# A change to a kernel

A Trainium2 kernel in Tile. Each change is traced through the code before it is run; then its result is given, and at the end why.

## The inputs

From the reference program:

~~~python
D_MODEL = 1024
BATCH = 1
SEQ = 512
DEPTH = 2
CHUNK = 64
Q_BLOCK = 128
MEM_LEN = 256
N_MIXERS = 2
ROPE_THETA = 500000.0
LN_EPS = 1e-5
DEEPNORM_ALPHA = (2.0 * DEPTH) ** 0.25
DEEPNORM_BETA = (8.0 * DEPTH) ** -0.25
DIFF_HEADS = 8
DIFF_HEAD_DIM = 64
DIFF_ROPE_DIM = DIFF_HEAD_DIM // 4
MLA_HEADS = 8
MLA_Q_RANK = 256
MLA_KV_RANK = 256
MLA_ROPE_DIM = 32
MLA_NOPE_DIM = 96
MLA_V_DIM = 128
IDX_HEADS = 16
IDX_DIM = 64
IDX_ROPE_DIM = IDX_DIM // 4
IDX_TOPK_MAX = 256
MEM_HEADS = 4
MEM_HEAD_DIM = D_MODEL // MEM_HEADS
N_GROUPS = 4
EXPERTS_PER_GROUP = 4
N_EXPERTS = N_GROUPS * EXPERTS_PER_GROUP
EXPERT_TOP_K = 2
EXPERT_FF = 512
N_DIFF_LAYERS = (DEPTH + 1) // 2
N_DSA_LAYERS = DEPTH // 2
kernel_name = "hybrid_diff_dsa_hmoe_deepnorm_encoder"
~~~

The reference program's inputs, by name, type and shape:

~~~text
x: float32 [1, 512, 1024]
mem: float32 [1, 256, 1024]
positions: int32 [1, 512]
a_w_in: float32 [1, 1024, 3072]
a_lambda: float32 [1, 4, 64]
a_subln_g: float32 [1, 128]
a_w_out: float32 [1, 1024, 1024]
b_w_in: float32 [1, 1024, 624]
b_q_norm_g: float32 [1, 256]
b_kv_norm_g: float32 [1, 256]
b_w_uq: float32 [1, 256, 1024]
b_w_qidx: float32 [1, 256, 1024]
b_w_uk: float32 [1, 8, 256, 96]
b_w_uv: float32 [1, 8, 256, 128]
b_w_out: float32 [1, 1024, 1024]
mem_w_kv: float32 [1024, 2048]
xa_w_q: float32 [2, 1024, 1024]
xa_w_out: float32 [2, 1024, 1024]
moe_w_group: float32 [2, 1024, 4]
moe_b_group: float32 [2, 4]
moe_w_expert: float32 [2, 1024, 16]
moe_b_expert: float32 [2, 16]
moe_w_gate: float32 [2, 16, 1024, 512]
moe_w_up: float32 [2, 16, 1024, 512]
moe_w_down: float32 [2, 16, 512, 1024]
ln_g: float32 [2, 3, 1024]
ln_b: float32 [2, 3, 1024]
~~~

## The kernel

This version passes the check below. Parts that the changes do not touch are left out, as marked.

~~~python
import math
import re
from contextlib import ExitStack
import numpy as np
import concourse.bass as bass
import concourse.tile as tile
from concourse import mybir
from concourse._compat import with_exitstack
from concourse.masks import make_identity
F32 = mybir.dt.float32
F32R = mybir.dt.float32r
F16 = mybir.dt.float16
BF16 = mybir.dt.bfloat16
I32 = mybir.dt.int32
AF = mybir.ActivationFunctionType
ALU = mybir.AluOpType
AX = mybir.AxisListType
ENG = mybir.EngineType
P = 128
D = 1024
S = 512
NT = S // P
MEM = 256
NE = 16
CHUNK = 64
EPS = 1e-5
ALPHA = (2.0 * 2) ** 0.25
NEG = -1.0e30
TOPK = 128
CAP = 128
NONE = 600
BIG = 4096.0
NX = 6
S0 = 2
DBL = (5, 11)
HP = 400
FILL = [["q2"], ["v1", "q3"], ["q4"], ["v2", "q5"], ["m0", "q6"], ["v3", "q7"], ["m1", "m2"], ["m3"]]
NFIRST = 3
RING = 7
EX = 8
XN = 57
DSA0 = ("P0", "P1", "F0 P2", "F1 P3")
DSA = ("F2 q0 F3 q1 s0 s1 q2 s2 q3 s3 u0 u1 u2 u3 "
       "k0 k1 k2 k3 k4 k5 k6 k7 v0 v1 v2 v3 x1 a0 x2 a1 x3 a2 a3")
LNS = 768
TG = 2
TLNS = 1024
TMAN = {mybir.EngineType.DVE}
SCT = 4
WB = 6
RB = 3
TWO_PI = 2.0 * math.pi
# ... lines 53 to 55 left out
RMAGIC = 1.5 * 2.0 ** 23
PI_IN = 3.1415925
IF_ENG = [ENG.PE, ENG.DVE, ENG.Activation, ENG.Pool, ENG.SP]
@with_exitstack
def encoder(ctx: ExitStack, tc: tile.TileContext, I, out):
    nc = tc.nc
    const = ctx.enter_context(tc.tile_pool(name="const", bufs=1))
    sb = ctx.enter_context(tc.tile_pool(name="sb", bufs=2))
    ps = ctx.enter_context(tc.tile_pool(name="ps", bufs=2, space=bass.MemoryType.PSUM))
    dr = ctx.enter_context(tc.tile_pool(name="dr", bufs=1, space=bass.MemoryType.DRAM))
    def mm(name):
        return ps.tile([P, 512], F32, tag="mm", name=name, bufs=2)
    def tp(name):
        return ps.tile([P, 512], F32, tag="tp", name=name, bufs=2)
    def sc2(name):
        return ps.tile([P, 1024], F32, tag="sc", name=name, bufs=2)
    BUFS = dict(a=3, b=2, c=2, d=2, e=2, f=2, g=2)
    def t4(tag, name, shape=None, dtype=F32):
        return sb.tile(shape or [P, 1024], dtype, tag=tag, name=name, bufs=BUFS[tag])
    def t2(tag, name, shape=None, dtype=F32):
        return sb.tile(shape or [P, 512], dtype, tag=tag, name=name, bufs=BUFS[tag])
    def act8(name, shape, dtype=F32R):
        return sb.tile(shape, dtype, tag="act", name=name, bufs=8)
    def w8(name, shape, dtype=F32R):
        return sb.tile(shape, dtype, tag="W", name=name, bufs=WB)
    def r8(name, shape):
        return sb.tile(shape, F32, tag="R", name=name, bufs=RB)
    class Tall:
        def __init__(self, name, dtype=F32R):
            self.t = [act8(f"{name}{q}", [P, 4, S], dtype) for q in range(2)]
        def __call__(self, k, c=slice(0, S)):
            return self.t[k // 4][:, k % 4, c]
    def small(name, shape, dtype=F32, bufs=2):
        return sb.tile(shape, dtype, tag="_" + re.sub(r"\d+", "", name), name=name, bufs=bufs)
    ctx.enter_context(tc.manual_schedule(engines={ENG.SP, ENG.Pool}))
    ident = const.tile([P, P], F32, name="ident")
    make_identity(nc, ident)
    junk = const.tile([P, 1024], BF16, name="junk")
    iota = sb.tile([P, P], F32, tag="e", name="iotaw", bufs=BUFS["e"])
    nc.gpsimd.iota(iota, pattern=[[1, P]], base=0, channel_multiplier=0, allow_small_or_imprecise_dtypes=True)
    iota16 = const.tile([P, P], F16, name="iota16")
    nc.vector.tensor_copy(iota16, iota)
    pidx = const.tile([P, 1], F32, name="pidx")
    nc.gpsimd.iota(pidx, pattern=[[0, 1]], base=0, channel_multiplier=1, allow_small_or_imprecise_dtypes=True)
    tokm = const.tile([P, NT], F16, name="tokm")
    tokf = const.tile([P, NT], F32, name="tokf")
# ... lines 102 to 104 left out
    tokp = const.tile([P, NT, 3], F32, name="tokp")
# ... lines 106 to 109 left out
    iotab = const.tile([P, P], F32, name="iotab")
    nc.vector.tensor_scalar(iotab, iota, BIG, None, op0=ALU.add)
    tri = const.tile([P, P], BF16, name="tri")
    nc.vector.tensor_scalar(tri, iota, pidx, None, op0=ALU.is_gt)
    iota_w = iota
    iota = const.tile([P, NE], F32, name="iota")
    nc.vector.tensor_copy(iota, iota_w[:, 0:NE])
    ones_b = const.tile([P, P], BF16, name="ones_b")
    nc.vector.memset(ones_b, 1.0)
    mrow = const.tile([1, P], BF16, name="mrow")
    nc.vector.memset(mrow[:, 0:CHUNK], NEG)
    nc.vector.memset(mrow[:, CHUNK:P], 0.0)
    mcol = const.tile([1, P], BF16, name="mcol")
    nc.vector.memset(mcol[:, 0:CHUNK], 0.0)
    nc.vector.memset(mcol[:, CHUNK:P], 1.0)
    posi = const.tile([P, NT], I32, name="posi")
    nc.gpsimd.dma_start(posi, I["positions"].rearrange("o (t p) -> p (o t)", p=P))
    CS = const.tile([P, NT, 32], F32, name="CS")
    SN = const.tile([P, NT, 32], F32, name="SN")
    CSD = const.tile([P, NT, 16], F32, name="CSD")
    SND = const.tile([P, NT, 16], F32, name="SND")
    def rope_tables():
        fr = const.tile([P, 16], F32, name="fr")
# ... lines 133 to 135 left out
        posf = const.tile([P, NT], F32, name="posf")
# ... lines 137 to 157 left out
    def rsqrt(x, n, name, mul, add):
# ... lines 159 to 173 left out
        return y
    def wsplit(raw, hi, lo, scale=None, chunks=1):
        if scale is None:
            n = raw.shape[1] // chunks
            for c in (slice(j * n, j * n + n) for j in range(chunks)):
                nc.scalar.activation(hi[:, c], raw[:, c], AF.Copy)
                nc.vector.tensor_tensor(lo[:, c], raw[:, c], hi[:, c].bitcast(F32), op=ALU.subtract)
        else:
            for k in range(raw.shape[1]):
                nc.scalar.activation(hi[:, k], raw[:, k], AF.Copy, scale=scale(k))
                nc.vector.scalar_tensor_tensor(lo[:, k], raw[:, k], scale(k), hi[:, k].bitcast(F32),
                                               op0=ALU.mult, op1=ALU.subtract)
        return hi, lo
    class Stream:
        def __init__(self):
            self.units, self.raw, self.n = [], {}, 0
        def add(self, name, src, shape=(P, 8, 256), scale=None, alloc=w8, depth=RB):
            loads = src if callable(src) else (lambda raw: [(raw, src)])
            self.units.append((name, loads, list(shape), scale, alloc, depth))
        def ahead(self, depth, q=nc.sync):
            for m in range(self.n, min(self.n + depth, len(self.units))):
                if m not in self.raw:
                    nm, loads, shape, _, alloc, _ = self.units[m]
                    self.raw[m] = r8(f"{nm}r", shape)
                    for sl, src in loads(self.raw[m]):
                        q.dma_start(sl, src)
        def get(self, name, chunks=1):
            n = self.n
            nm, _, shape, scale, alloc, depth = self.units[n]
            assert nm == name, (nm, name)
            self.ahead(1)
            W = wsplit(self.raw[n], alloc(name + "h", shape), alloc(name + "l", shape), scale, chunks)
            self.n += 1
            self.ahead(depth)
            return W
    U = Stream()
    def ts(t):
        return slice(t * P, (t + 1) * P)
    def mm3(o, terms):
        n = len(terms)
        for i, (lh, ll, rh, rl) in enumerate(terms):
            nc.tensor.matmul(o, lh, rh, start=i == 0, stop=False)
            nc.tensor.matmul(o, lh, rl, start=False, stop=False)
            nc.tensor.matmul(o, ll, rh, start=False, stop=i == n - 1)
    def split_evac(hi, lo, src):
        nc.scalar.activation(hi, src, AF.Copy)
        nc.vector.tensor_sub(lo, src, hi.bitcast(F32))
    def to_T(src, hT, t, name, halves=False):
        if halves:
            pts = [mm(f"{name}{q}") for q in range(2)]
# ... lines 224 to 237 left out
    def rope(dst, src, cs, sn, n, half, name):
        c = cs.unsqueeze(1).to_broadcast([P, n, 2 * half])
        t1 = small("rpa", [P, n, 2 * half], bufs=1)
        t2 = small("rpb", [P, n, 2 * half], bufs=1)
        nc.vector.tensor_tensor(t1, src, c, op=ALU.mult)
        nc.vector.tensor_tensor(t2[:, :, 0:half], src[:, :, half:],
                                sn[:, 0:half].unsqueeze(1).to_broadcast([P, n, half]), op=ALU.mult)
        nc.vector.tensor_tensor(t2[:, :, half:], src[:, :, 0:half],
                                sn[:, half:].unsqueeze(1).to_broadcast([P, n, half]), op=ALU.mult)
        nc.vector.tensor_tensor(dst, t1, t2, op=ALU.add)
    def load_gb(i, j, q=nc.gpsimd):
        g = t4("a", f"g{i}{j}")
        q.dma_start(g, I["ln_g"][i, j].partition_broadcast(P))
        b = t4("a", f"b{i}{j}")
        q.dma_start(b, I["ln_b"][i, j].partition_broadcast(P))
        return g, b
    def ln_stats(hx, sums, name, eps=EPS):
        nmu = small(name + "m", [P, 1])
        if len(sums) == 2:
            nc.vector.tensor_scalar(nmu, sums[0], sums[1], -1.0 / D, op0=ALU.add, op1=ALU.mult)
        else:
            nc.vector.tensor_scalar(nmu, sums[0], -1.0 / D, None, op0=ALU.mult)
        ss = small(name + "s", [P, 1])
        nc.scalar.activation(junk, hx, AF.Square, bias=nmu, accum_out=ss)
        return nmu, rsqrt(ss, 1, name, 1.0 / D, eps)
    def ln_scale(hx, nmu, gb):
        nc.vector.scalar_tensor_tensor(hx, hx, nmu, gb[0], op0=ALU.add, op1=ALU.mult)
    last_shift = [None]
    def ln_shift(hx, rstd, gb, n=LNS):
        c = slice(0, n)
        last = nc.vector.scalar_tensor_tensor(hx[:, c], hx[:, c], rstd, gb[1][:, c], op0=ALU.mult, op1=ALU.add)
        if n < D:
            c = slice(n, D)
            nc.gpsimd.tensor_scalar(hx[:, c], hx[:, c], rstd, None, op0=ALU.mult)
            nc.gpsimd.tensor_tensor(hx[:, c], hx[:, c], gb[1][:, c], op=ALU.add)
        last_shift[0] = last
    def out_proj(oT, src, ij, name, after, R=None, pre=None):
# ... lines 275 to 277 left out
        for hf in range(2):
            W = [U.get(f"{name}w{hf}{q}") for q in range(2)]
# ... lines 280 to 299 left out
    def reload(src, name, tags="abcd", q=nc.gpsimd, t0=0):
        hx = []
        for t, tag in enumerate(tags, t0):
            x = t4(tag, f"{name}{t}")
            q.dma_start(x, src[ts(t), :])
            hx.append(x)
        return hx
    def diff_attention(x_ap):
        w_in = I["a_w_in"][0]
        hT = (Tall("xTh"), Tall("xTl"))
# ... lines 310 to 325 left out
        nlam = const.tile([P, 1], F32, name="nlam")
# ... lines 327 to 333 left out
        def qk_proj(h):
            W = U.get(f"wqk{h}") if h else W0
# ... lines 336 to 368 left out
        def v_proj(g):
            W = U.get(f"wv{g}")
            vs[g] = t4("b", f"V{g}", [P, NT, 256])
            for th in range(2):
                pv = mm(f"pv{g}{th}")
                for u in range(2):
                    c = ts(2 * th + u)
                    mm3(pv[:, u * 256:(u + 1) * 256],
                        [(hT[0](k, c), hT[1](k, c), W[0][:, k, :], W[1][:, k, :]) for k in range(8)])
                nc.any.tensor_copy(vs[g][:, 2 * th:2 * th + 2, :], pv.rearrange("p (u n) -> p u n", u=2))
        def attend(h):
            V = vs[h // 2][:, :, ts(h % 2)]
            Q, K = qkT[h][:, 0], qkT[h][:, 1]
# ... lines 382 to 434 left out
    mk_d = dr.tile([4, P, 2, MEM], F32, name="mk_d")
    mv_d = dr.tile([4, P, 2, MEM], F32, name="mv_d")
    memT = []
    def mem_T():
        mh = w8("memTh", [P, 8, MEM])
        ml = w8("memTl", [P, 8, MEM])
        for u in range(2):
            mt = t4("d", f"mem{u}")
            nc.sync.dma_start(mt, I["mem"][0, u * P:(u + 1) * P, :])
            pt = sc2(f"mT{u}")
            for k in range(8):
                nc.tensor.transpose(pt[:, k * P:(k + 1) * P], mt[:, k * P:(k + 1) * P], ident)
            v = pt.rearrange("p (k n) -> p k n", k=8)
            split_evac(mh[:, :, ts(u)], ml[:, :, ts(u)], v)
        memT.extend([mh, ml])
    def mem_kv(h):
# ... lines 451 to 453 left out
        W = U.get(f"mwk{h}")
# ... lines 455 to 462 left out
        W = U.get(f"mwv{h}")
# ... lines 464 to 471 left out
    def mem_attention(i, hT):
        oT = (Tall(f"xoTh{i}"), Tall(f"xoTl{i}"))
        Qs = {}
        def q_proj(h):
            nm = f"{i}{h}"
            W = U.get(f"xwq{nm}")
            Q = Qs[h] = t4("a", f"xQ{nm}", [P, 2, S])
            o = [mm(f"xq{nm}{dt}") for dt in range(2)]
            for hf in range(2):
                c = slice(hf * 256, hf * 256 + 256)
                for dt in range(2):
                    mm3(o[dt][:, c], [(W[0][:, k, ts(dt)], W[1][:, k, ts(dt)], hT[0](k, c), hT[1](k, c))
                                      for k in range(8)])
            for dt in range(2):
                nc.any.tensor_copy(Q[:, dt, :], o[dt])
        def attend(h):
            nm = f"{i}{h}"
            Q = Qs[h]
# ... lines 490 to 528 left out
    h_d = dr.tile([S, D], F32, name="h_d")
    acc_d = dr.tile([S, D], F32, name="acc_d")
# ... lines 531 to 554 left out
        pt = tp(f"hTf{nm}")
# ... lines 556 to 569 left out
    def router_logits(R, t, stats):
        lg, rc = R["lg"][:, t, :], R["c"]
        nc.vector.scalar_tensor_tensor(lg, rc[:, 0:20], stats[0], lg, op0=ALU.mult, op1=ALU.add)
        nc.vector.tensor_tensor(lg, lg, R["lp"][:, 0:20], op=ALU.add)
        nc.vector.scalar_tensor_tensor(lg, lg, stats[1], rc[:, 20:40], op0=ALU.mult, op1=ALU.add)
    def router(i, R):
        lg = R["lg"]
        V = nc.vector
        n_ = [0]
        def T(shape, dtype=F32):
            n_[0] += 1
            if shape[1:] == [NT, NE] and dtype == F32:
                return sb.tile(shape, dtype, tag="rt", name=f"rt{i}_{n_[0]}", bufs=12)
            return sb.tile(shape, dtype, tag=f"rt{n_[0]}", name=f"rt{i}_{n_[0]}", bufs=1)
        def bc(x, n):
            return x.unsqueeze(2).to_broadcast([P, NT, n])
        def first(val, mx, n):
            m = T([P, NT, n])
            V.tensor_tensor(m, val, bc(mx, n), op=ALU.is_lt)
            V.scalar_tensor_tensor(m, m, 1000.0, iota[:, 0:n].unsqueeze(1).to_broadcast([P, NT, n]),
                                   op0=ALU.mult, op1=ALU.add)
            ix = T([P, NT])
            V.tensor_reduce(ix, m, axis=AX.X, op=ALU.min)
            oh = T([P, NT, n])
            V.tensor_tensor(oh, iota[:, 0:n].unsqueeze(1).to_broadcast([P, NT, n]), bc(ix, n), op=ALU.is_equal)
            return ix, oh
# ... lines 596 to 600 left out
        _, gsel = first(g, gm, 4)
# ... lines 602 to 614 left out
        sel = T([P, NT, 16])
        V.tensor_tensor(sel, oh1, oh2, op=ALU.add)
# ... lines 617 to 627 left out
        V.scalar_tensor_tensor(posm, pre, BIG, sel, op0=ALU.add, op1=ALU.mult)
# ... lines 629 to 707 left out
        V.tensor_reduce(xs, xm, axis=AX.X, op=ALU.add)
        V.tensor_scalar(xs, xs, float(NE - 1), None, op0=ALU.min)
        ex = T([P, NE])
        V.tensor_tensor(ex, exc, srv, op=ALU.subtract)
# ... lines 712 to 720 left out
    def expert_units(i, e):
        def w(nm):
            a = I["moe_w_" + nm][i]
            return a[e] if isinstance(e, int) else a[bass.ds(e, 1)].rearrange("o a b -> (o a) b")
        us = []
        for nm in ("gate", "up"):
            for kh in range(2):
                us.append((w(nm)[kh * 512:(kh + 1) * 512, :].rearrange("(k p) f -> p k f", p=P), [P, 4, 512]))
        for q in range(2):
            us.append((w("down")[q * 256:(q + 1) * 256, :].rearrange("(k p) f -> p k f", p=P), [P, 2, 1024]))
        return us
    last_ix = [None]
    def slot_tokens(pos, nm):
        o = tp(f"pi{nm}")
        for t in range(NT):
            oh = sb.tile([P, P], F16, tag="oh", name=f"oh{nm}{t}", bufs=2)
            nc.vector.tensor_scalar(oh, iota16, pos[:, t:t + 1], None, op0=ALU.is_equal)
            nc.tensor.matmul(o[:, 0:1], oh, tokm[:, t:t + 1], start=t == 0, stop=t == NT - 1)
        idx = small(f"ix{nm}", [P, 1], I32)
        last_ix[0] = nc.vector.tensor_scalar(idx, o[:, 0:1], float(NONE), None, op0=ALU.add)
        return idx
    def slot_rows(who, cv, e, base, nm):
        pw = small(f"pw{nm}", [P, NT, 8], bufs=3)
        pv = small(f"pv{nm}", [P, NT, 8], bufs=2)
        pb = small(f"pb{nm}", [P, NT, 6], BF16, bufs=3)
        for k, o in enumerate((pw, pv)):
            nc.vector.scalar_tensor_tensor(o, who[k].unsqueeze(2).to_broadcast([P, NT, 8]), e, cv[k],
                                           op0=ALU.is_equal, op1=ALU.mult)
# ... lines 749 to 751 left out
        for t in range(NT):
            oh.append(sb.tile([P, P], BF16, tag="ohf", name=f"oh{nm}{t}", bufs=4))
# ... lines 754 to 757 left out
        return pw, pb, oh
    def slot_sums(rows, nm):
        o = tp(f"pi{nm}")
        for t in range(NT):
            nc.tensor.matmul(o[:, 0:6], rows[2][t], rows[1][:, t, :], start=t == 0, stop=t == NT - 1)
        return o
    def slot_out(rows, o, nm):
        sw = small(f"sw{nm}", [P, 2], bufs=8)
        nc.vector.tensor_reduce(sw, o[:, 0:6].rearrange("p (a b) -> p a b", a=2), axis=AX.X, op=ALU.add)
        idx = small(f"sx{nm}", [P, 1], I32, bufs=8)
        nc.vector.tensor_scalar(idx, sw[:, 1:2], float(NONE), None, op0=ALU.add)
        return idx, sw[:, 0:1], rows[0]
    def slots(who, cv, e, base, nm):
        rows = slot_rows(who, cv, e, base, nm)
        return slot_out(rows, slot_sums(rows, nm), nm)
    def gather_begin(nm):
        x = t4("a", f"xg{nm}")
        nc.gpsimd.memset(x, 0.0)
        return x
    def gather(idx, x):
        nc.gpsimd.indirect_dma_start(out=x, out_offset=None, in_=h_d[:, :],
                                     in_offset=bass.IndirectOffsetOnAxis(ap=idx[:, 0:1], axis=0),
                                     bounds_check=S - 1, oob_is_err=False)
    def turn_mm(x, nm):
        pt = sc2(f"xgT{nm}")
        for k in range(8):
            nc.tensor.transpose(pt[:, ts(k)], x[:, ts(k)], ident)
        return pt.rearrange("p (k n) -> p k n", k=8)
    def turn_out(pt, nm, both=None):
        if both is None:
            both = (t4("b", f"xh{nm}", [P, 8, P], F32R), t4("c", f"xl{nm}", [P, 8, P], F32R))
        split_evac(both[0], both[1], pt)
        return both
    def ff_in(o, kh, xT, W):
        for k in range(4):
            a = 4 * kh + k
            for j, (l, r) in enumerate(((0, 0), (0, 1), (1, 0))):
                nc.tensor.matmul(o, xT[l][:, a, :], W[r][:, k, :], start=a == j == 0, stop=a == 7 and j == 2)
    def hid_T(hid, nm):
        pt = tp(f"hT{nm}")
        for f in range(4):
            nc.tensor.transpose(pt[:, ts(f)], hid[:, ts(f)], ident)
        return pt
    def hid_split(pt, nm, tag="e"):
        hs = [t2(tag, f"hs{v}{nm}", [P, 512], F32R) for v in "hl"]
        split_evac(hs[0], hs[1], pt)
        return hs
    def put_back(py, ix, sw, nm):
        y = t4("d", f"y{nm}")
        nc.scalar.activation(y, py, AF.Copy, scale=sw)
        nc.gpsimd.indirect_dma_start(out=acc_d[:, :], out_offset=bass.IndirectOffsetOnAxis(ap=ix[:, 0:1], axis=0),
                                     in_=y, in_offset=None, bounds_check=S - 1, oob_is_err=False,
                                     compute_op=ALU.add)
    def down_part(q, py, hs, Dq, halves=(0, 1)):
        for f in range(2):
            for n in halves:
                c = slice(n * 512, (n + 1) * 512)
                for k, (a, b) in enumerate(((0, 0), (0, 1), (1, 0))):
                    nc.tensor.matmul(py[:, c], hs[a][:, ts(2 * q + f)], Dq[b][:, f, c], start=q == f == k == 0,
                                     stop=q == f == 1 and k == 2)
    def moe_order():
        order = []
        for p in range(NE):
            down = [(p - 1, 4), (p - 1, 5)] if p else []
            into = [(p, j) for j in range(4)]
            order += into + down if p + 1 < NE else into[:2] + down + into[2:] + [(p, 4), (p, 5)]
        return order
    ORDER = moe_order()
    def ring_slot(n):
        return n if n < XN else n + 1
    PERM, XU = {}, {}
    def moe(i, R, before, after, first):
        rt = router(i, R)
        xg, xT = {}, {}
        blocks = {p: ([p, NE + DBL.index(p)] if p in DBL else [p]) for p in range(NE)}
        for v in range(2):
            xg[v] = gather_begin(f"{i}_{v}")
        posm = next(rt)
        SX = {}
        def rows(v):
            p = v if v < NE else DBL[v - NE]
            return slot_rows(who, cv, prm[:, p:p + 1], None if v < NE else float(CAP), f"{i}_{v}")
        def block(j):
            nm = f"{i}_x{j}"
            ix, sw, _ = slots(who, cv, xtra["e"][:, j:j + 1], xtra["b"][:, j:j + 1], nm)
            nc.gpsimd.memset(XG, 0.0)
            gather(ix, XG)
            turn_out(turn_mm(XG, nm), nm, XT)
            ev = nc.values_load(xtra["ei"][0:1, j:j + 1], engines=[ENG.SP], min_val=0, max_val=NE - 1)
            us = expert_units(i, ev)
            def W(q):
                src, shape = us[q]
                hi, lo, raw = [t.rearrange("p (a b) -> p a b", a=shape[1]) for t in X + [XR]]
                nc.sync.dma_start(raw, src)
                nc.scalar.activation(hi, raw, AF.Copy)
                nc.vector.tensor_tensor(lo, raw, hi.bitcast(F32), op=ALU.subtract)
                return hi, lo
            pg, pu = mm(f"pg{nm}"), mm(f"pu{nm}")
            hid = t2("f", f"hid{nm}")
            for kh in range(2):
                ff_in(pg, kh, XT, W(kh))
            nc.scalar.activation(hid, pg, AF.Silu)
            for kh in range(2):
                ff_in(pu, kh, XT, W(2 + kh))
            nc.vector.tensor_tensor(hid, hid, pu, op=ALU.mult)
            hs = hid_split(hid_T(hid, nm), nm, "g")
            py = sc2(f"py{nm}")
            for q in range(2):
                down_part(q, py, hs, W(4 + q))
            put_back(py, ix, sw, nm)
        def extra(j):
            with tc.If(nx > j):
                block(j)
                if j + 1 < NX:
                    extra(j + 1)
        def last_select():
            sel = t2("g", f"bsel{i}", [P, S], F32R)
            ix = small(f"lx{i}", [P, 1])
            nc.vector.tensor_copy(ix, SX[NE - 1][0])
            for t in range(NT):
                nc.vector.tensor_scalar(sel[:, ts(t)], iota16, float(t * P), ix, op0=ALU.add, op1=ALU.is_equal)
            return sel, SX[NE - 1][2]
        unit = dict(enumerate(first))
        made = [len(first)]
        used = [0]
        def refill(slot):
            while made[0] < len(ORDER) and ring_slot(made[0]) <= slot + RING:
                n = made[0]
                if n == XN and not X:
                    X.extend((act8, w8)[n % 7 % 2](f"X{i}{k}", [P, 2048]) for k in range(2))
                    if slot + RING == n:
                        return
                p, j = ORDER[n]
                unit[n] = U.get(f"mw{i}_{p}_{j}")
                made[0] += 1
        def take(p, j):
            n = used[0]
            assert ORDER[n] == (p, j), (ORDER[n], p, j)
            used[0] += 1
            return unit.pop(n), ring_slot(n)
        X = []
        pg, pu, hid, pt, hs, py, R_ = {}, {}, {}, {}, {}, {}, {}
        def name(v):
            return f"{i}_{v}"
        def way_in(o, cur, p, j):
            W, n = take(p, j)
            for v in cur:
                if j % 2 == 0:
                    o[v] = mm(f"p{'gu'[j // 2]}{name(v)}")
                ff_in(o[v], j % 2, xT[v], W)
            return n
        def way_down(p):
            for q in range(2):
                W, n = take(p, 4 + q)
                for v in blocks[p]:
                    if q == 0:
                        py[v] = sc2(f"py{name(v)}")
                    down_part(q, py[v], hs[v], W)
                if q:
                    for v in blocks[p]:
                        put_back(py.pop(v), *SX[v][:2], name(v))
                yield n
        def turn(v):
            pt = turn_mm(xg.pop(v), name(v))
            return lambda: xT.__setitem__(v, turn_out(pt, name(v)))
        with tc.manual_schedule(engines={ENG.PE, ENG.Activation, ENG.DVE}):
            for v in range(S0):
                gather(slot_tokens(posm[:, :, v], name(v)), xg[v])
                if v == 0:
                    refill(3 - RING)
            turn(0)()
            prm, PERM[i] = next(rt)
            refill(4 - RING)
            who, cv = next(rt)
            refill(6 - RING)
            for p in range(NE):
                cur, nxt = blocks[p], blocks.get(p + 1, [])
                new = blocks.get(p + 2, []) + (list(range(S0)) if p == 0 else [])
                for v in new:
                    if v >= S0:
                        xg[v] = gather_begin(name(v))
                refill(way_in(pg, cur, p, 0))
                n = way_in(pg, cur, p, 1)
                for v in cur:
                    hid[v] = t2("f", f"hid{name(v)}")
                    nc.scalar.activation(hid[v], pg.pop(v), AF.Silu)
                refill(n)
                for v in new:
                    R_[v] = rows(v)
                    if len(new) > 1:
                        SX[v] = slot_out(R_[v], slot_sums(R_[v], name(v)), name(v))
                if p + 1 == NE:
                    for n in way_down(p - 1):
                        refill(n)
                refill(way_in(pu, cur, p, 2))
                n = way_in(pu, cur, p, 3)
                for v in new:
                    if v not in SX:
                        pt[v] = slot_sums(R_[v], name(v))
                for v in cur:
                    nc.vector.tensor_tensor(hid[v], hid[v], pu.pop(v), op=ALU.mult)
                    xT.pop(v)
                for v in new:
                    if v not in SX:
                        SX[v] = slot_out(R_[v], pt.pop(v), name(v))
                    if v >= S0:
                        gather(SX[v][0], xg[v])
                for v in nxt[:1]:
                    done = turn(v)
                    refill(n)
                    done()
                if not nxt:
                    refill(n)
                if p == 2:
                    xtra = next(rt)
                if 0 < p < NE - 1:
                    down = way_down(p - 1)
                    refill(next(down))
                    n = next(down)
                for v in nxt[1:]:
                    turn(v)()
                pts = [hid_T(hid[v], name(v)) for v in cur]
                for k, v in enumerate(cur):
                    hs[v] = hid_split(pts[k], name(v), "eg"[k])
                if 0 < p < NE - 1:
                    refill(n)
                if p == 4:
                    nx = nc.values_load(xtra["n"][0:1, 0:1], engines=IF_ENG, min_val=0, max_val=NX)
                if p + 3 == NE:
                    sel, wsel = last_select()
                if p == EX:
                    XG = gather_begin(f"{i}_x")
                    XT = (t4("b", f"Xh{i}", [P, 8, P], F32R), t4("c", f"Xl{i}", [P, 8, P], F32R))
                    XR = r8(f"XR{i}", [P, 2048])
                    extra(0)
        nm = name(NE - 1)
        hT = hs[NE - 1]
        W = [take(NE - 1, 4 + q)[0] for q in range(2)]
        hx = reload(acc_d, f"mhx{i}", "aaab")
        gb = (t4("c", f"mg{i}"), t4("b", f"mb{i}"))
        nc.sync.dma_start(gb[0], I["ln_g"][i, 2].partition_broadcast(P))
        if i == 0:
            U.ahead(RB)
        nc.sync.dma_start(gb[1], I["ln_b"][i, 2].partition_broadcast(P))
        py = sc2(f"py{nm}")
        yh, yl = (t4("d", f"by{v}{i}", [P, D], F32R) for v in "hl")
        down_part(0, py, hT, W[0])
        for n in range(2):
            c = slice(n * 512, (n + 1) * 512)
            down_part(1, py, hT, W[1], (n,))
            with tc.high_priority(offset=HP):
                split_evac(yh[:, c], yl[:, c], py[:, c])
        before()
        sums, nmu, ss = (small(f"m{v}{i}", [P, NT]) for v in "snq")
        def add(t):
            pc = sc2(f"pc{nm}{t}")
            for n in range(2):
                c = slice(n * 512, (n + 1) * 512)
                nc.tensor.matmul(pc[:, c], sel[:, ts(t)], yh[:, c], start=True, stop=False)
                nc.tensor.matmul(pc[:, c], sel[:, ts(t)], yl[:, c], start=False, stop=True)
            nc.vector.scalar_tensor_tensor(hx[t], pc, wsel[:, t, 1:2], hx[t], op0=ALU.mult, op1=ALU.add,
                                           accum_out=sums[:, t:t + 1])
            nc.vector.tensor_scalar(nmu[:, t:t + 1], sums[:, t:t + 1], -1.0 / D, None, op0=ALU.mult)
            nc.scalar.activation(junk, hx[t], AF.Square, bias=nmu[:, t:t + 1], accum_out=ss[:, t:t + 1])
# ... lines 1022 to 1035 left out
    def dsa(hT, W3):
# ... lines 1037 to 1041 left out
        widx = const.tile([P, NT, 16], F32, name="widx")
        pbs = {}
        def compress_mm(t):
            c = ts(t)
            pb = pbs[t] = sc2(f"bp{t}")
            p1, p2 = pb[:, 0:512], pb[:, 512:624]
            for j, W in enumerate(W3[0:2]):
                mm3(p1[:, j * 256:(j + 1) * 256],
                    [(hT[0](k, c), hT[1](k, c), W[0][:, k, :], W[1][:, k, :]) for k in range(8)])
            mm3(p2, [(hT[0](k, c), hT[1](k, c), W3[2][0][:, k, :], W3[2][1][:, k, :]) for k in range(8)])
# ... lines 1052 to 1106 left out
        def qi(t):
            if "qi" not in W2:
                with tc.issue_after(last_shift[0].ins):
                    W2["qi"] = U.get("bwqi")
            qproj(W2["qi"], t, 16, 8, CSD, SND, qiT, "qi")
        def uq(t):
            if "uq" not in W2:
                W2["uq"] = U.get("bwuq")
            qproj(W2["uq"], t, 8, 16, CS, SN, qT, "uq")
# ... lines 1116 to 1144 left out
        def uk(h):
            if "uk" not in W2:
                W2["uk"] = U.get("bwuk")
            Wuk = W2["uk"]
            o = mm(f"bk{h}")
            nc.tensor.matmul(o, emb, krT, start=True, stop=False)
            for k in range(2):
                for a, b in ((0, 0), (0, 1), (1, 0)):
                    nc.tensor.matmul(o, Wuk[a][:, k, h, :], cT[b][:, 2 + k, :], start=False,
                                     stop=k == 1 and a == 1)
            nc.scalar.activation(kT(h), o, AF.Copy)
        V = []
# ... lines 1157 to 1171 left out
        def topk(t):
            m = masks[t]
            for r in range(TOPK // 8):
                m8 = small(f"m8{t}{r}", [P, 8], bufs=4)
                nc.vector.max(m8, m)
                nc.vector.match_replace(out=m, in_to_replace=m8, in_values=m, imm_value=3.0e8 * NEG)
            nc.vector.tensor_scalar(m, m, 3.0e8 * NEG, NEG, op0=ALU.not_equal, op1=ALU.mult)
# ... lines 1179 to 1222 left out
        def run(order):
            for st in order.split():
                steps[st[0]](int(st[1:]))
        return run, oT
    gsub = const.tile([P, 1], F32, name="gsub")
    gq = const.tile([P, 2], F32, name="gq")
    gkv = const.tile([P, 2], F32, name="gkv")
    def plan():
        def k256(ap, c):
            return ap[:, c:c + 256].rearrange("(k p) n -> p k n", p=P)
        def k2(ap):
            return ap.rearrange("(k p) n -> p k n", p=P)
        w_in = I["a_w_in"][0]
        def qk(h):
            def loads(raw):
                return [(raw[:, :, ts(j)],
                         w_in[:, j * D + h * P:j * D + (h + 1) * P].rearrange("(k p) n -> p k n", p=P))
                        for j in range(2)]
            U.add(f"wqk{h}", loads)
        def v(g):
            U.add(f"wv{g}", k256(w_in, 2 * D + g * 256))
        def m(h):
            U.add(f"mwk{h}", k256(I["mem_w_kv"], h * 256))
            U.add(f"mwv{h}", k256(I["mem_w_kv"], D + h * 256))
        for f in ["q0", "v0", "q1"] + sum(FILL, []):
            dict(q=qk, v=v, m=m)[f[0]](int(f[1]))
        def proj(name, ap, scale=None):
            for hf in range(2):
                for q in range(2):
                    U.add(f"{name}w{hf}{q}", k256(ap, hf * 512 + q * 256), scale=scale)
        def bq(k):
            return gq[:, k:k + 1]
        def bkv(k):
            return gkv[:, k:k + 1]
        def heads(ap, w):
            def loads(raw):
                if w < P:
                    nc.gpsimd.memset(raw[:, :, :, 0:P - w], 0.0)
                return [(raw[:, k, :, P - w:], ap[:, ts(k), :].rearrange("h p n -> p h n")) for k in range(2)]
            return loads
        for i in range(2):
            if i == 0:
                proj("op0", I["a_w_out"][0], lambda k: gsub)
            else:
# ... lines 1267 to 1269 left out
                U.add("bwr", w_b[:, 512:624].rearrange("(k p) n -> p k n", p=P), (P, 8, 112),
                      alloc=lambda name, shape: t4("d", name, shape, F32R))
                U.add("bwqi", k2(I["b_w_qidx"][0]), (P, 2, D), bq)
                U.add("bwuq", k2(I["b_w_uq"][0]), (P, 2, D), bq)
# ... lines 1274 to 1279 left out
            for n, (p, j) in enumerate(ORDER):
                def loads(raw, i=i, p=p, j=j):
                    if (i, p) not in XU:
                        e = p
                        if p >= S0:
                            e = nc.values_load(PERM[i][0:1, p:p + 1], engines=[ENG.SP], min_val=0, max_val=NE - 1)
                        XU[i, p] = expert_units(i, e)
                    return [(raw, XU[i, p][j][0])]
                free = ORDER.index((S0, 0)) if n < RING else len(ORDER)
                U.add(f"mw{i}_{p}_{j}", loads, (P, 4, 512) if j < 4 else (P, 2, 1024),
                      alloc=(act8, w8)[ring_slot(n) % 7 % 2], depth=min(RB - (XN <= n < XN + 2), free - n - 1))
    plan()
    nc.gpsimd.dma_start(gsub, I["a_subln_g"].rearrange("o d -> d o"))
    nc.gpsimd.dma_start(gq, I["b_q_norm_g"].rearrange("o (k p) -> p (o k)", p=P))
    nc.gpsimd.dma_start(gkv, I["b_kv_norm_g"].rearrange("o (k p) -> p (o k)", p=P))
    x_ap = I["x"][0]
    h2_d = dr.tile([S, D], F32, name="h2_d")
    oT = diff_attention(x_ap)
    nl = 2
    for i in range(nl):
        hT = (Tall(f"hTh{i}"), Tall(f"hTl{i}"))
        def after0(t, h):
            nc.gpsimd.dma_start(h_d[ts(t), :], h)
            to_T(h, hT, t, f"hT{i}{t}")
        out_proj(oT, h2_d if i else x_ap, (i, 0), f"op{i}", after0)
        oT = mem_attention(i, hT)
        R = router_begin(i)
        def after1(t, h):
            nc.gpsimd.dma_start(h_d[ts(t), :], h)
            nc.sync.dma_start(acc_d[ts(t), :], h)
        first = []
        def pre(t):
            if t < NFIRST:
                first.append(U.get(f"mw{i}_{ORDER[t][0]}_{ORDER[t][1]}"))
        out_proj(oT, h_d, (i, 1), f"xp{i}", after1, R, pre)
        gT, W3, D3 = [], [], []
        def before():
            if i + 1 < nl:
                gT.extend([Tall("gTh"), Tall("gTl")])
                W3.extend(U.get(n, SCT) for n in ("bwq", "bwkv"))
                D3.extend(dsa(gT, W3))
        def after2(t, h):
            if i + 1 == nl:
                nc.sync.dma_start(out[0, ts(t), :], h)
            else:
                nc.sync.dma_start(h2_d[ts(t), :], h)
                to_T(h, gT, t, f"gT{i}{t}", True)
                if t == 0:
                    W3.append(U.get("bwr", SCT))
                D3[0](DSA0[t])
# ... lines 1330 to 1333 left out
_INS = ["x", "mem", "positions", "a_w_in", "a_lambda", "a_subln_g", "a_w_out",
# ... lines 1335 to 1338 left out
_OUTS = [((1, 512, 1024), "float32")]
def kernel(**inputs):
# ... lines 1341 to 1344 left out
    for name in _INS:
        a = np.ascontiguousarray(inputs[name])
        arrays[f"in_{name}_dram"] = a
        aps[name] = nc.dram_tensor(f"in_{name}_dram", a.shape, mybir.dt.from_np(a.dtype), kind="ExternalInput").ap()
    outs = [nc.dram_tensor(f"out_{i}_dram", shape, mybir.dt.from_np(np.dtype(d)), kind="ExternalOutput").ap()
# ... lines 1350 to 1355 left out
~~~

## The check

Each version is built for the chip and then run in the instruction-level simulator with its race detector on. The run must end, and the outputs must be finite and agree with the reference within bounds. A version can fail by a data race, a semaphore race, a deadlock, NaN or inf, wrong values, a read of memory that it has not written, or a refusal by the build. The simulator fills memory that was never written with NaN and refuses most reads of bytes that still belong to an earlier tile. Tile gives a tile its slot at its first write; tiles of one tag take their slots in the order in which the code first writes them, while other ready work may be reordered; a deadlock over slots is found when the kernel is built.

## Change 1, to the kernel above

~~~diff
--- before.py
+++ after.py
@@ -37,8 +37,6 @@
 FILL = [["q2"], ["v1", "q3"], ["q4"], ["v2", "q5"], ["m0", "q6"], ["v3", "q7"], ["m1", "m2"], ["m3"]]
 NFIRST = 3
 RING = 7
-EX = 8
-XN = 57
 DSA0 = ("P0", "P1", "F0 P2", "F1 P3")
 DSA = ("F2 q0 F3 q1 s0 s1 q2 s2 q3 s3 u0 u1 u2 u3 "
        "k0 k1 k2 k3 k4 k5 k6 k7 v0 v1 v2 v3 x1 a0 x2 a1 x3 a2 a3")
@@ -725,9 +723,9 @@
         us = []
         for nm in ("gate", "up"):
             for kh in range(2):
-                us.append((w(nm)[kh * 512:(kh + 1) * 512, :].rearrange("(k p) f -> p k f", p=P), [P, 4, 512]))
+                us.append((w(nm).rearrange("(p k) f -> p k f", p=P)[:, 4 * kh:4 * kh + 4, :], [P, 4, 512]))
         for q in range(2):
-            us.append((w("down")[q * 256:(q + 1) * 256, :].rearrange("(k p) f -> p k f", p=P), [P, 2, 1024]))
+            us.append((w("down").rearrange("(p k) f -> p k f", p=P)[:, 2 * q:2 * q + 2, :], [P, 2, 1024]))
         return us
     last_ix = [None]
     def slot_tokens(pos, nm):
@@ -781,7 +779,7 @@
     def turn_mm(x, nm):
         pt = sc2(f"xgT{nm}")
         for k in range(8):
-            nc.tensor.transpose(pt[:, ts(k)], x[:, ts(k)], ident)
+            nc.tensor.transpose(pt[:, ts(k)], x.rearrange("n (p k) -> n k p", k=8)[:, k, :], ident)
         return pt.rearrange("p (k n) -> p k n", k=8)
     def turn_out(pt, nm, both=None):
         if both is None:
@@ -796,7 +794,7 @@
     def hid_T(hid, nm):
         pt = tp(f"hT{nm}")
         for f in range(4):
-            nc.tensor.transpose(pt[:, ts(f)], hid[:, ts(f)], ident)
+            nc.tensor.transpose(pt[:, ts(f)], hid.rearrange("n (p k) -> n k p", k=4)[:, f, :], ident)
         return pt
     def hid_split(pt, nm, tag="e"):
         hs = [t2(tag, f"hs{v}{nm}", [P, 512], F32R) for v in "hl"]
@@ -804,7 +802,8 @@
         return hs
     def put_back(py, ix, sw, nm):
         y = t4("d", f"y{nm}")
-        nc.scalar.activation(y, py, AF.Copy, scale=sw)
+        for n, o in enumerate(py) if isinstance(py, list) else [(slice(None), py)]:
+            nc.scalar.activation(y if n == slice(None) else y[:, n * 512:(n + 1) * 512], o, AF.Copy, scale=sw)
         nc.gpsimd.indirect_dma_start(out=acc_d[:, :], out_offset=bass.IndirectOffsetOnAxis(ap=ix[:, 0:1], axis=0),
                                      in_=y, in_offset=None, bounds_check=S - 1, oob_is_err=False,
                                      compute_op=ALU.add)
@@ -812,8 +811,9 @@
         for f in range(2):
             for n in halves:
                 c = slice(n * 512, (n + 1) * 512)
+                o = py[n] if isinstance(py, list) else py[:, c]
                 for k, (a, b) in enumerate(((0, 0), (0, 1), (1, 0))):
-                    nc.tensor.matmul(py[:, c], hs[a][:, ts(2 * q + f)], Dq[b][:, f, c], start=q == f == k == 0,
+                    nc.tensor.matmul(o, hs[a][:, ts(2 * q + f)], Dq[b][:, f, c], start=q == f == k == 0,
                                      stop=q == f == 1 and k == 2)
     def moe_order():
         order = []
@@ -823,8 +823,6 @@
             order += into + down if p + 1 < NE else into[:2] + down + into[2:] + [(p, 4), (p, 5)]
         return order
     ORDER = moe_order()
-    def ring_slot(n):
-        return n if n < XN else n + 1
     PERM, XU = {}, {}
     def moe(i, R, before, after, first):
         rt = router(i, R)
@@ -842,7 +840,11 @@
             ix, sw, _ = slots(who, cv, xtra["e"][:, j:j + 1], xtra["b"][:, j:j + 1], nm)
             nc.gpsimd.memset(XG, 0.0)
             gather(ix, XG)
-            turn_out(turn_mm(XG, nm), nm, XT)
+            for q in range(2):
+                o = tp(f"xgT{nm}{q}").rearrange("p (k n) -> p k n", k=4)
+                for k in range(4):
+                    nc.tensor.transpose(o[:, k, :], XG.rearrange("n (p k) -> n k p", k=8)[:, 4 * q + k, :], ident)
+                split_evac(XT[0][:, 4 * q:4 * q + 4, :], XT[1][:, 4 * q:4 * q + 4, :], o)
             ev = nc.values_load(xtra["ei"][0:1, j:j + 1], engines=[ENG.SP], min_val=0, max_val=NE - 1)
             us = expert_units(i, ev)
             def W(q):
@@ -861,7 +863,7 @@
                 ff_in(pu, kh, XT, W(2 + kh))
             nc.vector.tensor_tensor(hid, hid, pu, op=ALU.mult)
             hs = hid_split(hid_T(hid, nm), nm, "g")
-            py = sc2(f"py{nm}")
+            py = [mm(f"py{nm}{n}") for n in range(2)]
             for q in range(2):
                 down_part(q, py, hs, W(4 + q))
             put_back(py, ix, sw, nm)
@@ -880,22 +882,16 @@
         unit = dict(enumerate(first))
         made = [len(first)]
         used = [0]
-        def refill(slot):
-            while made[0] < len(ORDER) and ring_slot(made[0]) <= slot + RING:
-                n = made[0]
-                if n == XN and not X:
-                    X.extend((act8, w8)[n % 7 % 2](f"X{i}{k}", [P, 2048]) for k in range(2))
-                    if slot + RING == n:
-                        return
-                p, j = ORDER[n]
-                unit[n] = U.get(f"mw{i}_{p}_{j}")
+        def refill(n):
+            while made[0] < min(len(ORDER), n + RING + 1):
+                p, j = ORDER[made[0]]
+                unit[made[0]] = U.get(f"mw{i}_{p}_{j}")
                 made[0] += 1
         def take(p, j):
             n = used[0]
             assert ORDER[n] == (p, j), (ORDER[n], p, j)
             used[0] += 1
-            return unit.pop(n), ring_slot(n)
-        X = []
+            return unit.pop(n), n
         pg, pu, hid, pt, hs, py, R_ = {}, {}, {}, {}, {}, {}, {}
         def name(v):
             return f"{i}_{v}"
@@ -925,86 +921,87 @@
                 gather(slot_tokens(posm[:, :, v], name(v)), xg[v])
                 if v == 0:
                     refill(3 - RING)
+            refill(5 - RING)
             turn(0)()
             prm, PERM[i] = next(rt)
-            refill(4 - RING)
             who, cv = next(rt)
             refill(6 - RING)
+            late = None
             for p in range(NE):
                 cur, nxt = blocks[p], blocks.get(p + 1, [])
-                new = blocks.get(p + 2, []) + (list(range(S0)) if p == 0 else [])
+                new = blocks.get(p + 2, [])
                 for v in new:
-                    if v >= S0:
-                        xg[v] = gather_begin(name(v))
+                    xg[v] = gather_begin(name(v))
+                    R_[v] = rows(v)
+                    if len(new) > 1:
+                        SX[v] = slot_out(R_[v], slot_sums(R_[v], name(v)), name(v))
+                        gather(SX[v][0], xg[v])
+                if late is not None:
+                    refill(late)
                 refill(way_in(pg, cur, p, 0))
                 n = way_in(pg, cur, p, 1)
                 for v in cur:
                     hid[v] = t2("f", f"hid{name(v)}")
                     nc.scalar.activation(hid[v], pg.pop(v), AF.Silu)
                 refill(n)
-                for v in new:
-                    R_[v] = rows(v)
-                    if len(new) > 1:
-                        SX[v] = slot_out(R_[v], slot_sums(R_[v], name(v)), name(v))
                 if p + 1 == NE:
                     for n in way_down(p - 1):
                         refill(n)
                 refill(way_in(pu, cur, p, 2))
                 n = way_in(pu, cur, p, 3)
-                for v in new:
-                    if v not in SX:
-                        pt[v] = slot_sums(R_[v], name(v))
+                if len(new) == 1:
+                    pt = slot_sums(R_[new[0]], name(new[0]))
                 for v in cur:
                     nc.vector.tensor_tensor(hid[v], hid[v], pu.pop(v), op=ALU.mult)
                     xT.pop(v)
-                for v in new:
-                    if v not in SX:
-                        SX[v] = slot_out(R_[v], pt.pop(v), name(v))
-                    if v >= S0:
-                        gather(SX[v][0], xg[v])
+                if len(new) == 1:
+                    v = new[0]
+                    SX[v] = slot_out(R_[v], pt, name(v))
+                    gather(SX[v][0], xg[v])
                 for v in nxt[:1]:
                     done = turn(v)
                     refill(n)
                     done()
-                if not nxt:
-                    refill(n)
+                if p == 0:
+                    for v in range(S0):
+                        R_[v] = rows(v)
+                        SX[v] = slot_out(R_[v], slot_sums(R_[v], name(v)), name(v))
                 if p == 2:
                     xtra = next(rt)
                 if 0 < p < NE - 1:
                     down = way_down(p - 1)
                     refill(next(down))
-                    n = next(down)
+                    late = next(down)
                 for v in nxt[1:]:
                     turn(v)()
                 pts = [hid_T(hid[v], name(v)) for v in cur]
                 for k, v in enumerate(cur):
                     hs[v] = hid_split(pts[k], name(v), "eg"[k])
-                if 0 < p < NE - 1:
-                    refill(n)
+                if p + 3 == NE:
+                    sel, wsel = last_select()
                 if p == 4:
                     nx = nc.values_load(xtra["n"][0:1, 0:1], engines=IF_ENG, min_val=0, max_val=NX)
-                if p + 3 == NE:
-                    sel, wsel = last_select()
-                if p == EX:
-                    XG = gather_begin(f"{i}_x")
-                    XT = (t4("b", f"Xh{i}", [P, 8, P], F32R), t4("c", f"Xl{i}", [P, 8, P], F32R))
-                    XR = r8(f"XR{i}", [P, 2048])
-                    extra(0)
+            W = [take(NE - 1, 4 + q)[0] for q in range(2)]
+            hT = hs[NE - 1]
+            py = sc2(f"py{i}_{NE - 1}")
+            down_part(0, py, hT, W[0])
+            for n in range(2):
+                down_part(1, py, hT, W[1], (n,))
+            X = [w8(f"X{i}{k}", [P, 2048]) for k in range(2)]
+            XR = act8(f"XR{i}", [P, 2048], F32)
+            XG = gather_begin(f"{i}_x")
+            XT = (t4("b", f"Xh{i}", [P, 8, P], F32R), t4("c", f"Xl{i}", [P, 8, P], F32R))
+            extra(0)
         nm = name(NE - 1)
-        hT = hs[NE - 1]
-        W = [take(NE - 1, 4 + q)[0] for q in range(2)]
         hx = reload(acc_d, f"mhx{i}", "aaab")
         gb = (t4("c", f"mg{i}"), t4("b", f"mb{i}"))
         nc.sync.dma_start(gb[0], I["ln_g"][i, 2].partition_broadcast(P))
         if i == 0:
             U.ahead(RB)
         nc.sync.dma_start(gb[1], I["ln_b"][i, 2].partition_broadcast(P))
-        py = sc2(f"py{nm}")
         yh, yl = (t4("d", f"by{v}{i}", [P, D], F32R) for v in "hl")
-        down_part(0, py, hT, W[0])
         for n in range(2):
             c = slice(n * 512, (n + 1) * 512)
-            down_part(1, py, hT, W[1], (n,))
             with tc.high_priority(offset=HP):
                 split_evac(yh[:, c], yl[:, c], py[:, c])
         before()
@@ -1287,7 +1284,7 @@
                     return [(raw, XU[i, p][j][0])]
                 free = ORDER.index((S0, 0)) if n < RING else len(ORDER)
                 U.add(f"mw{i}_{p}_{j}", loads, (P, 4, 512) if j < 4 else (P, 2, 1024),
-                      alloc=(act8, w8)[ring_slot(n) % 7 % 2], depth=min(RB - (XN <= n < XN + 2), free - n - 1))
+                      alloc=(act8, w8)[n % 7 % 2], depth=min(RB, free - n - 1))
     plan()
     nc.gpsimd.dma_start(gsub, I["a_subln_g"].rearrange("o d -> d o"))
     nc.gpsimd.dma_start(gq, I["b_q_norm_g"].rearrange("o (k p) -> p (o k)", p=P))
~~~

### Trace

1. The diff in its order.
 - `EX`, `XN` removed.
 - `expert_units`: weight rows regrouped from `(k p)` to `(p k)`; raw shapes unchanged.
 - `turn_mm`, `hid_T`: transposes read with stride 8 and stride 4.
 - `put_back`, `down_part`: accept a list of two one-bank tiles.
 - `ring_slot` removed; `refill`, `take` and the `alloc`/`depth` of `U.add` follow plain n.
 - `block`: turn goes through two `tp` tiles, `py` through two `mm` tiles.
 - Prologue: `refill(5 - RING)` before `turn(0)`, `refill(4 - RING)` gone.
 - Loop: `gather_begin` and `rows` at the head of p, `rows(0)`, `rows(1)` after the turn at p = 0, second down refill postponed as `late`, final `refill(n)` without `nxt` gone.
 - `extra(0)` moves from p = 8 to after the loop, after the last expert's down matmuls. X in tag W, XR in tag act, XG in a, XT in b and c.

2. Weight layout. Does the contraction still pair equal rows? `x.rearrange("n (p k) -> n k p", k=8)[:, k, :]` gives x[n, 8p+k]. The weights give row 8p + (4kh + k), and `ff_in` uses a = 4kh + k. For down, `hid_T` gives hid[n, 4p+f], the weight row is 4p + 2q + f, and the index is `2 * q + f`. Both pair. Strides of 32 and 16 bytes stay inside one partition, within `x` of 1024 and `hid` of 512 elements. The block's turn uses the same rule with 4q + k.

3. `put_back`: for a single tile, n is `slice(None)` and `y` is written whole. For a list n is 0 or 1 and each half is written. In `down_part` each of the two banks gets `start` at q = f = k = 0, so each bank's group is started separately. The Trainium skill says that `first_mm` clears the bank of its output only, so the two groups do not disturb each other.

4. Ring. ORDER has 4 + 14·6 + 8 = 96 units. Act holds 8 tiles, hence 4 units, and W holds 6, hence 3. n % 7 % 2 puts residues 0, 2, 4, 6 in act and 1, 3, 5 in W. Unit n + 7 therefore has the tag of unit n.
 - First trips: three units exist, `refill(-4)` makes up to 3, `refill(-2)` makes 4 and 5, `refill(-1)` makes 6. After use of 0, `refill(0)` makes 7.
 - Middle: at p = 2 units from 10 on are used, and `refill(8)` at p = 1 has made up to 15; `late` is 9 and makes 16.
 - Last: p = 15 uses 88, 89, then 90, 91 for down, then 92, 93, and 94, 95. `refill(88)` reaches 95, so the dropped last refill had nothing to make.

5. Does the earlier refill ask for PERM too soon? Unit 10 is the first with p = 2. `get` of unit 5 looks 3 ahead, to 8; unit 6 looks to 9. Unit 10 is asked for with unit 7, after `PERM[i] = next(rt)`. This stays in order. The router's own lines are left out.

6. Tag a, 3 slots. At p = 3 xg4, xg5 and xg16 are live; xg3 was turned at p = 2. At p = 4 xg6 takes the slot of xg4, turned at the end of p = 3. At p = 9 the trip with 11 and 17 is alike. Three at most.

7. Tag `ohf`, 4 slots, all taken by one `rows`. At p = 0 `rows(2)` is followed by its `slot_sums` before `rows(0)`, and each of 0 and 1 has its sums before the next `rows`. For [5, 16] the sums come inside the loop. No `rows` waits for a later matmul. `pw` of block 15 stays live in `wsel`, but no later `rows(v)` is written, and the extra blocks' names reduce to another tag, `_pw_x`.

8. Names. `pt` and `py` are rebound from dictionaries in `moe`. `turn` has its own `pt`, and `way_down` last reads `py` at p = 15, before the rebinding. `block` has its own `py`, `hid`, `hs` and `W`.

9. PSUM while the extra blocks run. The outer `py` holds one sc slot, and the block no longer takes sc. Its mm tiles are first written as pg, pu, py0, py1: pg is free after Silu and pu after the multiply, both before the down matmuls. The tp tiles go one after another: slot sums, two turns, `hid_T`. Each has an evacuation before the next reuse.

10. SBUF tags of the moved block. X takes W slots of unit 89 (finished). XR takes an act slot of unit 90 (finished). XT takes b and c, where the last xT is read no more. The y tile takes d before `yh` and `yl` are first written. All these close.

11. Tag g remains, with `g=2` in BUFS. Its users printed are `hid_split(pts[k], name(v), "eg"[k])` for the second block of a pair, `sel = t2("g", f"bsel{i}", [P, S], F32R)`, and in `block` the line `hs = hid_split(hid_T(hid, nm), nm, "g")`. Are two slots enough when the extra blocks run?
 - `hid_split` builds two tiles, `hsh` and `hsl`, both of tag g, both read by `down_part`.
 - The pair 11/17 has its g tiles read by `way_down(11)` at p = 12.
 - At p = 13 (`p + 3 == NE`) `last_select` writes `sel`: one g slot taken.
 - `sel` is read by `nc.tensor.matmul(pc[:, c], sel[:, ts(t)], yh[:, c], ...)` in `add(t)`, traced after `extra(0)` and after `before()`.
 - In the before version `extra(0)` ran at p = 8, with `sel` not yet written, so both g slots were available to it.
 - Now `extra(0)` stands after p = 15. `hsh` takes the second slot. `hsl` needs a third, or the release of `sel`.

12. Can `sel` be released first? Its last reader on PE comes later than the If, and the If is scheduled as one unit, so no outside matmul can enter it. The reader also needs `yh`, split after the If. The release of `sel` waits for the If to end, and the If waits for `hsl`'s slot. This does not depend on `nx` at run time, since the block is scheduled whatever the count is. Nothing in the diff changes BUFS or the "g" in `block`.

13. Weighing. Layout, ring order, PSUM banks and tags a, b, c, d, W, act and `ohf` hold. Tag g needs three live tiles in two slots, on every schedule and already in the first layer. The forecast is a slot deadlock found at the build, before any value is computed.

Verdict before the run: it deadlocks (chance of passing: 4 in 100).

### Result

The version deadlocked.

~~~text
DeadlockException: Deadlock detected!
Tile hsh0_x0_8756 (needed by I-8633, BassTileConditionalBlock from kernel.py::871) is waiting for a slot of tag 'g' of pool 'sb' (bufs=2); only 1 of that tag's slots is held (by bsel0_8355), but this control-flow block can't start until as many are free as its body uses.
If the tiles on a line above must be live at the same time, raise bufs= for their tag or give some of them another tag.
  line 1348, in kernel: with tile.TileContext(nc, schedule_with_timeline_sim=True) as tc:
~~~

## Trying a fix

Steps 11 and 12 found this. The message names `hsh0_x0_8756`, the If I-8633 and holder `bsel0_8355`: one of two `g` slots is held, while the block needs both. Tag `e` is the repair because the last expert's halves there are read before `extra(0)`.

~~~diff
--- before.py
+++ after.py
@@ -863,5 +863,5 @@
                 ff_in(pu, kh, XT, W(2 + kh))
             nc.vector.tensor_tensor(hid, hid, pu, op=ALU.mult)
-            hs = hid_split(hid_T(hid, nm), nm, "g")
+            hs = hid_split(hid_T(hid, nm), nm)
             py = [mm(f"py{nm}{n}") for n in range(2)]
             for q in range(2):
~~~

The default tag `e` has two slots of the same tile shape. Its last users, the halves of block 15, are read only by `down_part` calls traced before the If, so both slots can free while `sel` stays in `g`. No space is added. The body's other tags also close on the printed lines. The remaining risk is a fault that the build stop hid, in the left-out lines or the moved block's slots. Chance of passing: 82 in 100.

The patched version passed the check.

The pass confirms that the slot cycle is gone and that no further fault of the version shows in the check; the patched version was not run on a chip. The patch cures the fault and gives up nothing of the change: the last expert's down matmuls already stand before `extra(0)`. Another place to mend is `last_select()`, whose call could stand behind `extra(0)`. That was not tried.

## Why change 1 failed

The deciding rule is the message's: a control-flow block whose tiles of a tag are first written inside it starts only when as many slots of that tag are free as its body uses. A tile whose last reader stands behind the block and cannot be reordered ahead of it cannot give its slot up before that. In the kernel before the change, `extra(0)` ran at p = 8, before `sel` was written and after block 16's g tiles had been read at p = 6, so both slots could be free.

On a chip. The build stops while the instructions are being ordered, so no program exists and nothing reaches a chip.

The trace in hindsight. The forecast was right, and steps 11 and 12 decided it. Step 11 is false in "`hsh` takes the second slot": the message has `hsh0_x0` itself waiting and only `bsel0` holding a slot, because the block claims both slots before it starts. Step 12 repeats this in "the If waits for `hsl`'s slot"; it waits for 2 free slots. The total of three tiles against two slots stands. The ring counts (96 units, 88 to 95 in the last trip) recount correctly. The pass of the patched version settles the doubts on layout, ring and other tags as far as the check reaches, and so also the router's lines that step 5 left open.

To carry over. When a conditional block is moved, add up per tag the slots that its whole body needs and the tiles live across its new place. If a held tile's last reader comes after the block and cannot be reordered ahead of it, the block must fit in the remaining slots.
